# A change to a kernel

A Trainium2 kernel in Tile for eight cores. Each change is traced through the code before it is run; then its result is given, and at the end why.

## The inputs

From the reference program:

~~~python
D_MODEL = 1024
BATCH = 1
SEQ = 128
DEPTH = 1
DEC_BATCH = 1
DEC_SEQ = 512
PAST_LEN = 128
GRID_W = 64
N_HEADS = 6
HEAD_DIM = 64
V_DIM = 2 * HEAD_DIM
ATTN_QK_WIDTH = N_HEADS * 2 * HEAD_DIM
ATTN_V_WIDTH = N_HEADS * V_DIM
N_FOURIER_GROUPS = 4
FOURIER_GROUP_DIM = 64
FOURIER_WIDTH = N_FOURIER_GROUPS * FOURIER_GROUP_DIM
IN_WIDTH = 2 * ATTN_QK_WIDTH + ATTN_V_WIDTH + FOURIER_WIDTH + 2 * D_MODEL
N_EXPERTS = 16
CAPACITY_FACTOR = 2
D_FF = 2816
ROPE_THETA = 10000.0
Q_BLOCK = 128
EPS = 1e-6
SUBLN_EPS = 1e-5
N_MOD = 6
kernel_name = 'hybrid_diffusion_diffattn_fnet_ec'
_drawn_inputs = setup_float32
def setup_float32(seed: int = 0) -> dict:
    key = jax.random.key(0)
    ks = jax.random.split(key, 32)
    f32 = jnp.float32
    nrm = lambda k, shape, s: jax.random.normal(k, shape, f32) * s
    return {
        'x_prompt': nrm(ks[0], (BATCH, SEQ, D_MODEL), 1.0),
        'x_sample': nrm(ks[1], (DEC_BATCH, DEC_SEQ, D_MODEL), 1.0),
        'c': nrm(ks[2], (DEC_BATCH, D_MODEL), 1.0),
        'cache_k': nrm(ks[3], (DEC_BATCH, DEPTH, N_HEADS, PAST_LEN, 2 * HEAD_DIM), 1.0),
        'cache_v': nrm(ks[4], (DEC_BATCH, DEPTH, N_HEADS, PAST_LEN, V_DIM), 1.0),
        'c_ctx': nrm(ks[5], (D_MODEL,), 1.0),
        'w_mod': nrm(ks[6], (DEPTH, D_MODEL, N_MOD * D_MODEL), 0.5 * D_MODEL ** -0.5),
        'b_mod': nrm(ks[7], (DEPTH, N_MOD * D_MODEL), 0.02),
        'g_pre_mix': 1.0 + nrm(ks[8], (DEPTH, D_MODEL), 0.02),
        'g_post_mix': 1.0 + nrm(ks[9], (DEPTH, D_MODEL), 0.02),
        'g_pre_ffn': 1.0 + nrm(ks[10], (DEPTH, D_MODEL), 0.02),
        'g_post_ffn': 1.0 + nrm(ks[11], (DEPTH, D_MODEL), 0.02),
        'w_in': nrm(ks[12], (DEPTH, D_MODEL, IN_WIDTH), D_MODEL ** -0.5),
        'lam_q1': nrm(ks[13], (DEPTH, HEAD_DIM), 0.1),
        'lam_k1': nrm(ks[14], (DEPTH, HEAD_DIM), 0.1),
        'lam_q2': nrm(ks[15], (DEPTH, HEAD_DIM), 0.1),
        'lam_k2': nrm(ks[16], (DEPTH, HEAD_DIM), 0.1),
        'g_subln': 1.0 + nrm(ks[17], (DEPTH, V_DIM), 0.02),
        'w_proj_attn': nrm(ks[18], (DEPTH, ATTN_V_WIDTH, D_MODEL), ATTN_V_WIDTH ** -0.5),
        'w_proj_fourier': nrm(ks[19], (DEPTH, FOURIER_WIDTH, D_MODEL), FOURIER_WIDTH ** -0.5),
        'w_out': nrm(ks[20], (DEPTH, D_MODEL, D_MODEL), D_MODEL ** -0.5),
        'w_router': nrm(ks[21], (DEPTH, D_MODEL, N_EXPERTS), D_MODEL ** -0.5),
        'w_gate': nrm(ks[22], (DEPTH, N_EXPERTS, D_MODEL, D_FF), D_MODEL ** -0.5),
        'w_up': nrm(ks[23], (DEPTH, N_EXPERTS, D_MODEL, D_FF), D_MODEL ** -0.5),
        'w_down': nrm(ks[24], (DEPTH, N_EXPERTS, D_FF, D_MODEL), D_FF ** -0.5),
    }
def setup_float32(seed=0):
    import zlib
    import numpy as np
    out = dict(_drawn_inputs(seed))
    spreads = {}
    factors = {'g_post_ffn': 8.0, 'lam_k1': 2.902, 'lam_k2': 2.874, 'g_subln': 3.295}
    for name, (base, spread) in spreads.items():
        noise = np.random.default_rng([zlib.crc32(name.encode()), seed]).standard_normal(out[name].shape)
        drawn = base * np.exp(spread * noise) if base else spread * noise
        out[name] = __import__('jax').numpy.asarray(drawn.astype(out[name].dtype))
    for name, factor in factors.items():
        out[name] = (out[name] * factor).astype(out[name].dtype)
    return out
def setup_inputs():
    return {k: jnp.asarray(v).astype(jnp.bfloat16) for k, v in setup_float32(0).items()}
~~~

## The kernel

This version passes the check below. Parts that the changes do not touch are left out, as marked.

~~~python
import numpy as np
import concourse.bass as bass
from concourse import mybir
C8 = ("core_a", "core_b", "hbm")
F32 = mybir.dt.float32
BF = mybir.dt.bfloat16
ACT = mybir.ActivationFunctionType
ALU = mybir.AluOpType
AX = mybir.AxisListType
GROUPS = [list(range(8))]
NF = 2816
def input_shard_spec():
    e = (None, C8, None, None)
    return {"w_gate": e, "w_up": e, "w_down": e, "w_mod": (None, None, C8), "b_mod": (None, C8)}
def _tables():
    import ml_dtypes
    bf = ml_dtypes.bfloat16
    p = np.arange(128)
    ident = np.eye(128)
    swap = np.zeros((128, 128))
# ... lines 21 to 26 left out
    i2 = np.zeros((128, 64))
# ... lines 28 to 30 left out
    t = np.arange(512)
    ar = fr[:, None] * np.where(isrow[:, None], (t // 64)[None, :], (t % 64)[None, :])
    consta = np.concatenate([ident, swap, i2, np.cos(ar), np.sin(ar)], 1).astype(np.float32)
    q = np.arange(64)
    a64 = 2 * np.pi * ((q[:, None] * q[None, :]) % 64) / 64
    sc = 1.0 / np.sqrt(512 * 64)
    d64 = np.concatenate([np.kron(np.eye(2), np.cos(a64)) * sc, np.kron(np.eye(2), -np.sin(a64)) * sc], 1)
    tt = (4 * np.arange(128)[None, :] + np.arange(4)[:, None]).reshape(-1)
    ang = 2 * np.pi * ((p[:, None] * tt[None, :]) % 512) / 512
    f = np.concatenate([np.cos(ang), np.sin(ang), -np.cos(ang), d64], 1)
    fh = f.astype(np.float32).astype(bf)
    fl = (f - fh.astype(np.float64)).astype(bf)
    constb = np.concatenate([fh, fl], 1)
    msk = np.zeros((8, 128, 2), np.float32)
# ... lines 45 to 47 left out
def kernel(tc, ins, outs):
    nc = tc.nc
    V, S, G, T, SY = nc.vector, nc.scalar, nc.gpsimd, nc.tensor, nc.sync
# ... lines 51 to 56 left out
    def mm(out, lhsT, rhs, start, stop):
        return T.matmul(out, lhsT, rhs, start=start, stop=stop, skip_group_check=True)
    def hl(hi, lo, src, eng=None):
        S.copy(hi, src)
        V.tensor_tensor(lo, src, hi, ALU.subtract)
    wg, wu, wd = ins["w_gate"], ins["w_up"], ins["w_down"]
    last_w = []
    def wdma(out, in_):
        i = SY.dma_start(out=out, in_=in_)
        if len(last_w) >= 3:
            tc.add_manual_dep(
                i.ins, last_w[-3].ins.name, mybir.DependencyInfo(mybir.DependencyClass.Sync, mybir.DependencyReason.DATA), reason="pace"
            )
        last_w.append(i)
        return i
    import contextlib
# ... lines 73 to 79 stand in the diff
            def __init__(self, lo, hi):
                self.pos, self.hi = int((lo - 26) * KB), int((hi - 26) * KB)
            def tile(self, shape, dt, name, bufs=1):
                n = int(np.prod(shape[1:])) * (4 if dt == F32 else 2)
                n = (n + 31) // 32 * 32
                off = self.pos
                self.pos += n * bufs
                assert self.pos <= self.hi, (name, self.pos, self.hi)
                if bufs == 1:
                    return big.tile(shape, dt, name=name, offset=off)
                return lambda i: big.tile(shape, dt, name=f"{name}{i}", offset=off + (i % bufs) * n)
        nbank = [0]
        def bank(name, dt=F32, b=None):
            if b is None:
                b = nbank[0] % 8
                nbank[0] += 1
            return psum.tile([128, 512 if dt == F32 else 1024], dt, name=name, tag=f"ps{b}")
        NS = 39
        slots = []
# ... lines 99 to 105 left out
        def free_zone(lo, hi):
            a = lo
            while a + 4 <= hi + 1e-6:
                slots.append(int((a - 26) * KB))
# ... lines 110 to 126 left out
        ident = keep.tile([128, 128], F32, name="identf")
        i2 = keep.tile([128, 64], F32, name="i2")
        idb = keep.tile([128, 128], BF, name="idb")
        ones = keep.tile([128, 128], F32, name="ones")
        bd = keep.tile([128, 128], F32, name="bd")
        win_t = keep.tile([128, 960], BF, name="wint")
        winp = keep.tile([128, 128], BF, name="winp")
        iota = keep.tile([128, 64], F32, name="iota")
        msks = keep.tile([128, 2], F32, name="msks")
        vT = keep.tile([128, 64], F32, name="vT")
        mall = keep.tile([128, 48, 2], F32, name="mall")
        a1x = keep.tile([128, 8, 80], F32, name="a1x")
        a2x = keep.tile([128, 8, 80], F32, name="a2x")
        g2x = keep.tile([128, 8, 80], F32, name="g2x")
        s2x = keep.tile([128, 8, 80], F32, name="s2x")
        xTo = keep.tile([128, 8, 80], F32, name="xTo")
        epsb = keep.tile([128, 1], F32, name="epsb")
# ... lines 144 to 150 stand in the diff
        att = Zone(99, 131)
        four = Zone(131, 171)
        wpo = Zone(171, 203)
        gpay = mix.tile([128, 8, 2, 80], F32, name="gpay")
        grec = mix.tile([128, 8, 2, 80], F32, name="grec")
        opay = mix.tile([128, 8, 2, 80], BF, name="opay")
        orec = mix.tile([128, 8, 2, 80], BF, name="orec")
        kvp = mix.tile([128, 2, 128], BF, name="kvp")
        kvr = mix.tile([128, 8, 2, 128], BF, name="kvr")
        man_st = contextlib.ExitStack()
        man_st.enter_context(tc.manual_schedule(engines={mybir.EngineType.PE, mybir.EngineType.DVE, mybir.EngineType.Activation, mybir.EngineType.SP}))
        vrc = keep.tile([22, 128], BF, name="vrc")
        SY.dma_start(out=vrc[0:8, :], in_=ins["c"][0].rearrange("(k p) -> k p", p=128))
        SY.dma_start(out=vrc[16:22, :], in_=ins["b_mod"][0].rearrange("(k p) -> k p", p=128))
        S.dma_start(out=vrc[8:16, :], in_=ins["c_ctx"].rearrange("(k p) -> k p", p=128))
        wm = xpool.tile([128, 8, 768], BF, name="wm")
        wmsrc = ins["w_mod"][0].rearrange("(k p) f -> p k f", p=128)
        SY.dma_start(out=wm[:, 0:4], in_=wmsrc[:, 0:4])
        S.dma_start(out=wm[:, 4:8], in_=wmsrc[:, 4:8])
        xt = xpool.tile([128, 5, 1024], BF, name="xt")
        xsrc = ins["x_sample"][0].rearrange("(i p) d -> p i d", p=128)
        SY.dma_start(out=xt[:, 0:2], in_=xsrc[:, 0:2])
        SY.dma_start(out=xt[:, 2:4], in_=xsrc[:, 2:4])
        SY.dma_start(out=xt[:, 4], in_=ins["x_prompt"][0])
        G.memset(idb[:], 0.0)
        G.affine_select(idb[:], idb[:], [[-1, 128]], ALU.not_equal, 1.0, base=0, channel_multiplier=1)
        vrow = keep.tile([48, 128], BF, name="vrow")
        G.memset(vrow[:], 0.0)
        for j, nm in enumerate(["g_pre_mix", "g_post_mix", "g_pre_ffn", "g_post_ffn"]):
# ... lines 180 to 187 stand in the diff
        def win_load(j, base):
            return SY.dma_start(out=win[:, j], in_=winsrc[:, :, bass.ds(pid * 128 + base, 128)])
        win_load(0, 0)
        pv = bank("pv", BF, 1)
        T.transpose(pv[:, 0:22], vrc[:], idb[0:22, 0:22])
        cnd = keep.tile([128, 22], F32, name="cnd")
        V.tensor_copy(cnd[:], pv[:, 0:22])
        ce = keep.tile([128, 16], F32, name="ce")
        S.activation(ce[:], cnd[:, 0:16], ACT.Tanh, scale=0.5)
        V.scalar_tensor_tensor(ce[:], ce[:], 1.0, cnd[:, 0:16], ALU.add, ALU.mult)
        mv = keep.tile([128, 8, 4], BF, name="mv")
        cev = ce[:].rearrange("p (s k) -> p k s", s=2)
        V.tensor_copy(mv[:, :, 0:2], cev)
        V.tensor_tensor(mv[:, :, 2:4], cev, mv[:, :, 0:2], ALU.subtract)
        pm = bank("pm", F32, 0)
# ... lines 203 to 208 left out
        V.tensor_tensor(mloc[:], ms[:, :, 0:2], ms[:, :, 2:4], ALU.add)
        mready = V.scalar_tensor_tensor(mloc[:], mloc[:], 0.5, cnd[:, 16:22].unsqueeze(2).broadcast_to([128, 6, 2]), ALU.mult, ALU.add)
# ... lines 211 to 221 left out
        ck = mix.tile([128, 128], BF, name="ck")
        SY.dma_start(out=ck[:], in_=ins["cache_k"][0, 0, bass.ds(head, 1)].rearrange("o t d -> (o t) d"))
        ca = four.tile([128, consta.shape[1]], F32, name="ca")
# ... lines 225 to 232 left out
        cb = four.tile([128, 2, 1792], BF, name="cb")
        SY.dma_start(out=cb[:], in_=d_cb[:, :].rearrange("p (a f) -> p a f", a=2))
        lamr = mix.tile([128, 4, 64], BF, name="lamr")
        for j, nm in enumerate(["lam_q1", "lam_k1", "lam_q2", "lam_k2"]):
            G.dma_start(out=lamr[:, j, :], in_=ins[nm][0:1, :].broadcast_to([128, 64]))
# ... lines 238 to 243 left out
        xo = mix.tile([80, 1024], BF, name="xo")
# ... lines 245 to 250 left out
            return mall[:, 8 * i:8 * i + 8, :]
        def gv(j):
            return vT[:, 8 * j:8 * j + 8]
        ss = keep.tile([128, 5], F32, name="ss")
        junk = xpool.tile([128, 1024], BF, name="junk")
        xT = hpool.tile([128, 8, 640], BF, name="xT")
        for i in range(5):
            pb = bank("pxt", BF, 4 + i % 4)
            for k in range(8):
                T.transpose(pb[:, k * 128:(k + 1) * 128], xt[:, i, k * 128:(k + 1) * 128], idb[:])
            V.tensor_copy(xT[:, :, i * 128:(i + 1) * 128], pb[:].rearrange("p (a b) -> p a b", a=8))
            S.activation(junk[:], xt[:, i], ACT.Square, accum_out=ss[:, i:i + 1])
# ... lines 263 to 311 stand in the diff
        klo = att.tile([128, 768], BF, name="klo")
        vf = four.tile([128, 5, 128], F32, name="vf")
# ... lines 314 to 320 stand in the diff
                S.activation(hhi[:, k, sl], xT[:, k, sl], ACT.Copy, scale=g_)
                V.scalar_tensor_tensor(hlo[:, k, sl], xT[:, k, sl], g_, hhi[:, k, sl], ALU.mult, ALU.subtract)
        def qkmm(k):
            for hx in (hhi, hlo):
                f = k == 0 and hx is hhi
                l = k == 7 and hx is hlo
                mm(bq[:], win[:, 0, k], hx[:, k, 0:512], f, l)
                mm(bp[:, 0:128], win[:, 0, k], hx[:, k, 512:640], f, l)
                if hx is hhi:
                    mm(bsh[:, 0:4], win[:, 0, k], shm[:, k].rearrange("p s h -> p (s h)"), f, k == 7)
                mm(bk[:], win[:, 1, k], hx[:, k, 0:512], f, l)
                mm(bp[:, 128:256], win[:, 1, k], hx[:, k, 512:640], False, l)
                if hx is hhi:
                    mm(bsh[:, 4:8], win[:, 1, k], shm[:, k].rearrange("p s h -> p (s h)"), False, k == 7)
# ... lines 335 to 407 stand in the diff
            V.tensor_tensor(t2[:], sws[j][:], rSf, ALU.mult)
# ... lines 409 to 499 stand in the diff
                a = slice(t * 128, (t + 1) * 128)
                seq.append((ah[:, a], vhi[:, vt]))
                if vt > 0:
# ... lines 503 to 517 stand in the diff
        def dmm(out, terms):
            seq = []
            for idx, toff, r in terms:
                rh = cb[:, 0, 0:1536].rearrange("p (a t) -> p a t", a=3)[:, toff:toff + 2, r * 128:(r + 1) * 128]
                rl = cb[:, 1, 0:1536].rearrange("p (a t) -> p a t", a=3)[:, toff:toff + 2, r * 128:(r + 1) * 128]
                h_, l_ = (vhi[:, 5], vlo[:, 5]) if idx == 5 else (bh[:, idx], bl[:, idx])
                seq += [(h_, rh), (l_, rh), (h_, rl)]
            for n, (l, rr_) in enumerate(seq):
                mm(out, l, rr_, n == 0, n == len(seq) - 1)
        xh = four.tile([128, 2, 640], BF, name="xh")
        xl = four.tile([128, 2, 640], BF, name="xl")
        fmm = att.tile([128, 640], F32, name="fmm")
        def fft_a():
            G.tensor_tensor(bt[:, 6:8], vf[:, 0:2], vf[:, 2:4], ALU.add)
            G.tensor_tensor(bt[:, 2:4], vf[:, 0:2], vf[:, 2:4], ALU.subtract)
            G.tensor_tensor(bt[:, 0], bt[:, 6], bt[:, 7], ALU.add)
            G.tensor_tensor(bt[:, 1], bt[:, 6], bt[:, 7], ALU.subtract)
            G.tensor_tensor(bt[:, 4], vf[:, 3], vf[:, 1], ALU.subtract)
            G.tensor_copy(vhi[:, 1:6], vf[:])
            G.tensor_copy(bh[:], bt[:, 0:5])
            G.tensor_tensor(vlo[:, 1:6], vf[:], vhi[:, 1:6], ALU.subtract)
# ... lines 539 to 545 stand in the diff
                dstl = xl[:, :, 0:512].rearrange("p a (u r) -> p a r u", r=4)[:, :, r]
            else:
                dsth, dstl = xh[:, :, 512:640], xl[:, :, 512:640]
            w = 2.0 if r == 4 else 1.0
# ... lines 550 to 556 stand in the diff
                cs = slice(1536 + a * 128, 1536 + a * 128 + 128)
                seq += [(cb[:, 0, cs], xh[:, a, sl]), (cb[:, 1, cs], xh[:, a, sl]), (cb[:, 0, cs], xl[:, a, sl])]
            for m, (l, r) in enumerate(seq):
# ... lines 560 to 573 stand in the diff
                f = pieces.pop(0)()
                if f is not None:
                    late.append(f)
        late = []
        def flush():
# ... lines 579 to 596 stand in the diff
            a_av(i)
# ... lines 598 to 603 stand in the diff
        G.tensor_copy(kvp[:, 1], vhi[:, 5])
        free_zone(49, 89)
        gsub = keep.tile([128, 1], F32, name="gsub")
        V.tensor_scalar(gsub[:], vT[:, 38:39], 1.0 - (0.8 - 0.6 * float(np.exp(0.0))), msks[:, 0:1], ALU.mult, ALU.mult)
        pay = four.tile([128, 640], F32, name="pay")
        for i0, n in ((0, 4), (4, 1)):
            pt = bank("pot", F32, 6 + i0 // 4)
            for i in range(n):
                T.transpose(pt[:, i * 128:(i + 1) * 128], on[:, i0 + i], ident[:])
            sl = slice(i0 * 128, (i0 + n) * 128)
            V.scalar_tensor_tensor(pay[:, sl], pt[:, 0:n * 128], gsub[:], fmm[:, sl], ALU.mult, ALU.add)
        for sl, d0, w in ((slice(0, 512), 0, 64), (slice(512, 640), 64, 16)):
            hi = opay[:, :, 0, d0:d0 + w]
            lo = opay[:, :, 1, d0:d0 + w]
            hl(hi, lo, pay[:, sl].rearrange("p (s t) -> p s t", s=8))
        with tc.collective(replica_groups=GROUPS, shared_outs=[grec[:], orec[:], kvr[:]], sems=3) as cc:
            cc.remote_dma_broadcast_einops(
                grec[:].rearrange("p s a t -> p s (a t)"), gpay[:].rearrange("p s a t -> p s (a t)"), remote_sem=cc.sems[0], rearrange="R p S f -> S p R f"
# ... lines 622 to 643 left out
        man_st.close()
        pxo = bank("pxo", BF)
        for k in range(8):
            T.transpose(pxo[:, k * 80:(k + 1) * 80], xo[:, k * 128:(k + 1) * 128], idb[0:80, 0:80])
        V.tensor_copy(xTo[:], pxo[:, 0:640].rearrange("p (k t) -> p k t", k=8))
        tb = keep.tile([128, 8, 2, 3], F32, name="tb")
        V.tensor_tensor(tb[:, :, :, 0], mod(2), gv(1).unsqueeze(2).broadcast_to([128, 8, 2]), ALU.mult)
        V.tensor_tensor(tb[:, :, :, 1], mod(5), gv(3).unsqueeze(2).broadcast_to([128, 8, 2]), ALU.mult)
        V.tensor_scalar(tb[:, :, :, 2], mod(4), 1.0, None, ALU.add)
        V.tensor_tensor(tb[:, :, :, 2], tb[:, :, :, 2], gv(2).unsqueeze(2).broadcast_to([128, 8, 2]), ALU.mult)
        for s, sl in ((0, slice(0, 64)), (1, slice(64, 80))):
            w = sl.stop - sl.start
            for dst, src in ((a1x, tb[:, :, s, 0]), (a2x, tb[:, :, s, 1]), (g2x, tb[:, :, s, 2]), (s2x, mod(3)[:, :, s])):
                G.tensor_copy(dst[:, :, sl], src.unsqueeze(2).broadcast_to([128, 8, w]))
# ... lines 658 to 663 left out
        tok = Zone(99, 115)
        tok2 = Zone(171, 204)
        mgh = tok.tile([128, 8, 80], BF, name="mgh")
        taf = tok.tile([128, 4, 80], F32, name="ta", bufs=1)
        tff = tok.tile([128, 4, 80], F32, name="tf", bufs=1)
        mgl = tok.tile([128, 8, 80], BF, name="mgl")
        for hf in range(2):
            pa, pf = bank("pa"), bank("pfb")
            for d4 in range(4):
                dt_ = hf * 4 + d4
                ds_ = slice(dt_ * 128, dt_ * 128 + 128)
                o = slice(d4 * 80, d4 * 80 + 80)
# ... lines 676 to 678 left out
                for e in range(2):
                    for a in range(2):
                        mm(pf[:, o], wpf[:, e, ds_], orec[:, 6 + e, a], e == 0 and a == 0, e == 1 and a == 1)
            ta, tf = taf, tff
            h4 = slice(hf * 4, hf * 4 + 4)
            V.scalar_tensor_tensor(ta[:], grec[:, h4, 0], 1.0, pa[:, 0:320].rearrange("p (k t) -> p k t", k=4), ALU.add, ALU.mult)
            V.scalar_tensor_tensor(tf[:], grec[:, h4, 1], 1.0, pf[:, 0:320].rearrange("p (k t) -> p k t", k=4), ALU.add, ALU.mult)
            V.tensor_tensor(ta[:], ta[:], tf[:], ALU.add)
            S.activation(mgh[:, h4], ta[:], ACT.Copy, scale=0.5)
            V.scalar_tensor_tensor(mgl[:, h4], ta[:], 0.5, mgh[:, h4], ALU.mult, ALU.subtract)
        yT = tok.tile([128, 8, 80], F32, name="yT")
        ysq = tok.tile([128, 8, 80], F32, name="ysq")
        for hf in range(2):
            py = bank("py")
            for e4 in range(4):
                es = slice((hf * 4 + e4) * 128, (hf * 4 + e4 + 1) * 128)
                o = slice(e4 * 80, e4 * 80 + 80)
# ... lines 696 to 698 left out
            h4 = slice(hf * 4, hf * 4 + 4)
            v = py[:, 0:320].rearrange("p (k t) -> p k t", k=4)
            S.activation(ysq[:, h4], v, ACT.Square)
            V.tensor_copy(yT[:, h4], v)
        def norm_rstd(sqt, name):
            b = bank("pn")
            for k in range(8):
                mm(b[:, 0:80], ones[:], sqt[:, k], k == 0, k == 7)
            r = tok.tile([128, 80], F32, name=name)
            S.activation(r[:], b[:, 0:80], ACT.Sqrt, scale=1.0 / 1024, bias=epsb[:])
            V.reciprocal(r[:], r[:])
            return r[:].unsqueeze(1).broadcast_to([128, 8, 80])
# ... lines 711 to 714 left out
        V.tensor_tensor(x1[:], xTo[:], yT[:], ALU.add)
        S.activation(ysq[:], x1[:], ACT.Square)
# ... lines 717 to 720 left out
        V.tensor_tensor(h2[:], h2[:], s2x[:], ALU.add)
# ... lines 722 to 726 left out
        pl = bank("pl")
        for k in range(8):
            mm(pl[:, 0:16], h2d[:, k], wrf[:, k], k == 0, k == 7)
        pl2 = bank("pl2")
# ... lines 731 to 734 left out
        for src, np_ in ((pl, 128), (pl2, 16)):
            sm = keep.tile([128, 2], F32, name=f"sm{np_}")
            ex = keep.tile([128, 16], F32, name=f"ex{np_}")
            V.reduce_max(sm[0:np_, 0:1], src[0:np_, 0:16], axis=AX.X, negate=True)
            S.activation(ex[0:np_], src[0:np_, 0:16], ACT.Exp, bias=sm[0:np_, 0:1], accum_out=sm[0:np_, 1:2])
# ... lines 740 to 747 left out
        for hf in range(2):
            ph = bank("ph")
            for k4 in range(4):
                T.transpose(ph[0:80, k4 * 128:(k4 + 1) * 128], h2[:, hf * 4 + k4], ident[:])
            S.copy(h2r[:, hf * 512:(hf + 1) * 512], ph[0:80, :])
# ... lines 753 to 756 left out
        with tc.collective(replica_groups=GROUPS, shared_outs=[a1[:], apr[:], h2s[:], h2p[:]], sems=4) as cc:
            cc.remote_dma_broadcast_einops(a1[:].unsqueeze(2), apay[:].unsqueeze(2), remote_sem=cc.sems[0], rearrange="R p S f -> S p R f")
# ... lines 759 to 768 left out
        V.tensor_tensor(rd[:], i2[:].unsqueeze(1).broadcast_to([128, 8, 64]), a1[:].unsqueeze(2).broadcast_to([128, 8, 64]), ALU.mult)
        prow = bank("prow")
# ... lines 771 to 773 left out
        for r in range(8):
            V.scalar_tensor_tensor(jk[:], prow[:], a1[:, r:r + 1], win_t[:, 448 - 64 * r:960 - 64 * r], ALU.subtract, ALU.is_ge, accum_out=rank[:, r:r + 1])
        rdp = tok2.tile([128, 2, 128], F32, name="rdp")
        V.tensor_tensor(rdp[:], ident[:].unsqueeze(1).broadcast_to([128, 2, 128]), apr[:].unsqueeze(2).broadcast_to([128, 2, 128]), ALU.mult)
        prp = bank("prp")
        mm(prp[:, 0:256], ones[:], rdp[:].rearrange("p a b -> p (a b)"), True, True)
        rankp = keep.tile([128, 2], F32, name="rankp")
        for e in range(2):
            V.scalar_tensor_tensor(jk[:, 0:128], prp[:, e * 128:(e + 1) * 128], apr[:, e:e + 1], winp[:], ALU.subtract, ALU.is_ge, accum_out=rankp[:, e:e + 1])
        oh = tok2.tile([64, 8, 2, 64], BF, name="oh")
        ohp = tok2.tile([128, 2, 16], BF, name="ohp")
        for e in range(2):
            ps = slice(64 * e, 64 * e + 64)
            V.tensor_tensor(oh[:, :, e], iota[ps].unsqueeze(1).broadcast_to([64, 8, 64]), rank[ps].unsqueeze(2).broadcast_to([64, 8, 64]), ALU.is_equal)
        V.tensor_tensor(ohp[:], iota[:, 0:16].unsqueeze(1).broadcast_to([128, 2, 16]), rankp[:].unsqueeze(2).broadcast_to([128, 2, 16]), ALU.is_equal)
        for hf in range(2):
            pxe = bank("pxe")
            for k4 in range(4):
                ks = slice((hf * 4 + k4) * 128, (hf * 4 + k4 + 1) * 128)
# ... lines 793 to 795 left out
            for e in range(2):
                (S.copy if e else V.tensor_copy)(xe[:, hf * 4:hf * 4 + 4, e, 0:64], pv4[:, :, e])
        pxp = bank("pxp")
# ... lines 799 to 806 left out
        for e in range(2):
            G.tensor_tensor(ohg[:, :, e], oh[:, :, e], a1b[:, e].unsqueeze(2).broadcast_to([64, 8, 64]), ALU.mult)
        ohgp = tok2.tile([128, 2, 16], BF, name="ohgp")
        G.tensor_tensor(ohgp[:], ohp[:], apr[:].unsqueeze(2).broadcast_to([128, 2, 16]), ALU.mult)
        for e in range(2):
            G.memset(pg[e][:], 0.0)
            pt = bank("ptg", BF)
            for r in range(8):
                T.transpose(pt[0:64, r * 64:(r + 1) * 64], ohg[:, r, e], idb[0:64, 0:64])
            V.tensor_copy(pg[e][0:64, :, 0:64], pt[0:64, 0:512].rearrange("p (r t) -> p r t", r=8))
            pt2 = bank("ptg2", BF)
            T.transpose(pt2[64:80, 0:128], ohgp[:, e], idb[:])
# ... lines 819 to 821 left out
        fp = Zone(99, 115)
        ye = [fp.tile([80, 1024], BF, name=f"ye{e}") for e in range(2)]
        hidf = fp.tile([128, 22, 80], BF, name="hid", bufs=2)
        sgf = fp.tile([128, 480], F32, name="sg", bufs=2)
        groups = [(0, 6), (6, 12), (12, 18), (18, 22)]
        nsg = 0
        for e in range(2):
            hid = hidf(e)
            for j0, j1 in groups:
                n = (j1 - j0) * 80
                bg, bu = bank("bg"), bank("bu")
                for b, wch in ((bg, 0), (bu, 1)):
                    for j in range(j0, j1):
                        jj, a = j // 2, j % 2
                        o = slice((j - j0) * 80, (j - j0 + 1) * 80)
# ... lines 837 to 841 left out
                S.activation(sg[:, 0:n], bg[:, 0:n], ACT.Silu)
# ... lines 843 to 846 left out
            pd = [bank("pd"), bank("pd")]
# ... lines 848 to 852 left out
            S.copy(ye[e][:, 0:512], pd[0][0:80, :])
            V.tensor_copy(ye[e][:, 512:1024], pd[1][0:80, :])
        tail = Zone(171, 203)
        fp = Zone(49, 81)
        cp = tail.tile([128, 8, 8, 80], BF, name="cp")
        cr = tail.tile([128, 8, 640], BF, name="cr")
        for k in range(8):
            for hf in range(2):
                b = bank("pcb")
                for e in range(2):
                    mm(b[:, 0:320], ye[e][:, k * 128:(k + 1) * 128], pg[e][:, hf * 4:hf * 4 + 4].rearrange("p r t -> p (r t)"), e == 0, e == 1)
                (S.copy if hf else V.tensor_copy)(cp[:, hf * 4:hf * 4 + 4, k], b[:, 0:320].rearrange("p (r t) -> p r t", r=4))
# ... lines 865 to 869 left out
        for hf in range(2):
            b = bank("psm")
            for r in range(8):
                mm(b[:, 0:320], idb[:], cr[:, r, hf * 320:(hf + 1) * 320], r == 0, r == 7)
            h4 = slice(hf * 4, hf * 4 + 4)
            v = b[:, 0:320].rearrange("p (k t) -> p k t", k=4)
            S.activation(y2q[:, h4], v, ACT.Square)
            V.tensor_tensor(y2[:, h4], v, a2x[:, h4], ALU.mult)
        b = bank("pn2")
        for k in range(8):
            mm(b[:, 0:80], ones[:], y2q[:, k], k == 0, k == 7)
        r3 = fp.tile([128, 80], F32, name="r3")
        S.activation(r3[:], b[:, 0:80], ACT.Sqrt, scale=1.0 / 1024, bias=epsb[:])
        V.reciprocal(r3[:], r3[:])
        V.tensor_tensor(y2[:], y2[:], r3[:].unsqueeze(1).broadcast_to([128, 8, 80]), ALU.mult)
        V.tensor_tensor(y2[:], y2[:], x1[:], ALU.add)
        fr = fp.tile([80, 1024], BF, name="fr")
        for hf in range(2):
            ph = bank("phf")
            for k4 in range(4):
                T.transpose(ph[0:80, k4 * 128:(k4 + 1) * 128], y2[:, hf * 4 + k4], ident[:])
            (S.copy if hf else V.tensor_copy)(fr[:, hf * 512:(hf + 1) * 512], ph[0:80, :])
# ... lines 892 to 896 left out
        S.dma_start(out=outs[0][0].rearrange("(r p) d -> p r d", r=8), in_=fin[64:80])
~~~

## The check

Each version is built for the chip and then run in the instruction-level simulator with its race detector on. The run must end, and the outputs must be finite and agree with the reference within bounds. A version can fail by a data race, a semaphore race, a deadlock, NaN or inf, wrong values, a read of memory that it has not written, or a refusal by the build. The simulator fills memory that was never written with NaN and refuses most reads of bytes that still belong to an earlier tile. Tile gives a tile its slot at its first write; tiles of one tag take their slots in the order in which the code first writes them, while other ready work may be reordered; a deadlock over slots is found when the kernel is built.

## Change 1, to the kernel above

~~~diff
--- before.py
+++ after.py
@@ -73,7 +73,8 @@
     st = contextlib.ExitStack()
     with st:
         keep = st.enter_context(tc.sbuf_pool(name="keep", bufs=1))
-        psum = st.enter_context(tc.psum_pool(name="psum", bufs=1))
+        psum_st = contextlib.ExitStack()
+        psum = psum_st.enter_context(tc.psum_pool(name="psum", bufs=1))
         big = st.enter_context(tc.sbuf_pool(name="big", bufs=1))
         KB = 1024
         class Zone:
@@ -144,7 +145,7 @@
         wr = keep.tile([128, 8, 16], BF, name="wr")
         wrf = keep.tile([128, 8, 16], F32, name="wrf")
         lam = keep.tile([128, 4], F32, name="lam")
-        nhalf = keep.tile([128, 10], F32, name="nhalf")
+        nhalf = keep.tile([128, 5], F32, name="nhalf")
         mix = Zone(26, 49)
         hpool = Zone(49, 89)
         xpool = Zone(99, 131)
@@ -180,8 +181,7 @@
             G.dma_start(out=vrow[8 * j:8 * j + 8, :], in_=ins[nm][0].rearrange("(k p) -> k p", p=128))
         G.dma_start(out=vrow[38:39, :], in_=ins["g_subln"][0:1, :])
         G.memset(ones[:], 1.0)
-        G.memset(nhalf[:, 0:5], -0.5)
-        G.memset(nhalf[:, 5:10], 0.5)
+        G.memset(nhalf[:], -0.5)
         G.tensor_copy(ident[:], idb[:])
         win = hpool.tile([128, 5, 8, 128], BF, name="win")
         winsrc = ins["w_in"][0].rearrange("(k p) f -> p k f", p=128)
@@ -263,49 +263,23 @@
         pv2 = bank("pv2", BF, 1)
         T.transpose(pv2[:, 0:48], vrow[:], idb[0:48, 0:48])
         V.tensor_copy(vT[:, 0:48], pv2[:, 0:48])
-        rst = keep.tile([128, 10], F32, name="rst")
+        rst = keep.tile([128, 5], F32, name="rst")
         rd5 = xpool.tile([128, 5, 128], F32, name="rd5")
-        rd6 = xpool.tile([128, 5, 128], F32, name="rd6")
         rstb = four.tile([128, 640], F32, name="rstb")
-        stdr = four.tile([2, 640], F32, name="stdr")
-        rb_ = []
-        def rows():
-            G.tensor_scalar(rst[:, 0:5], ss[:], 1.0 / 1024, 1e-6, ALU.mult, ALU.add)
-            G.tensor_copy(rst[:, 5:10], rst[:, 0:5])
-            G.tensor_tensor(rst[:], rst[:], nhalf[:], ALU.pow)
-            idv = ident[:].unsqueeze(1).broadcast_to([128, 5, 128])
-            G.tensor_tensor(rd5[:], idv, rst[:, 0:5].unsqueeze(2).broadcast_to([128, 5, 128]), ALU.mult)
-            G.tensor_tensor(rd6[:], idv, rst[:, 5:10].unsqueeze(2).broadcast_to([128, 5, 128]), ALU.mult)
-        def rows_mm():
-            b0, b1 = bank("brs0", F32, 5), bank("brs1", F32, 6)
-            mm(b0[:], ones[:], rd5[:, 0:4].rearrange("p a b -> p (a b)"), True, True)
-            mm(b1[:, 0:128], ones[:], rd5[:, 4], True, True)
-            b2 = bank("brs2", F32, 7)
-            mm(b2[0:2, :], ones[:, 0:2], rd6[:, 0:4].rearrange("p a b -> p (a b)"), True, True)
-            mm(b1[0:2, 128:256], ones[:, 0:2], rd6[:, 4], True, True)
-            rb_.extend([b0, b1, b2])
-        def rows_cp():
-            b0, b1, b2 = rb_
-            S.copy(rstb[:, 0:512], b0[:])
-            S.copy(rstb[:, 512:640], b1[:, 0:128])
-            S.copy(stdr[:, 0:512], b2[0:2, :])
-            S.copy(stdr[:, 512:640], b1[0:2, 128:256])
-        rows()
+        G.tensor_scalar(rst[:], ss[:], 1.0 / 1024, 1e-6, ALU.mult, ALU.add)
+        G.tensor_tensor(rst[:], rst[:], nhalf[:], ALU.pow)
+        G.tensor_tensor(rd5[:], ident[:].unsqueeze(1).broadcast_to([128, 5, 128]), rst[:].unsqueeze(2).broadcast_to([128, 5, 128]), ALU.mult)
         gs1 = keep.tile([128, 8, 2], F32, name="gs1")
         V.tensor_scalar(gs1[:], mod(1), 1.0, None, ALU.add)
         V.tensor_tensor(gs1[:], gs1[:], gv(0).unsqueeze(2).broadcast_to([128, 8, 2]), ALU.mult)
         shm = keep.tile([128, 8, 2, 2], BF, name="shm")
         V.tensor_copy(shm[:, :, :, 0], mod(0))
         V.tensor_tensor(shm[:, :, :, 1], mod(0), shm[:, :, :, 0], ALU.subtract)
-        lt = mix.tile([128, 2, 64], F32, name="lt")
-        V.tensor_tensor(lt[:], lamr[:, 0::2], lamr[:, 1::2], ALU.mult)
-        V.reduce_sum(lam[:, 0:2], lt[:], axis=AX.X)
-        S.activation(lam[:, 0:2], lam[:, 0:2], ACT.Exp)
         hhi = hpool.tile([128, 8, 640], BF, name="hhi")
         hlo = hpool.tile([128, 8, 640], BF, name="hlo")
         bq, bk, bv, bp = [bank(n, F32, i) for i, n in enumerate(("bq", "bk", "bv", "bp"))]
         bsh = bank("bsh", F32, 4)
-        zb = keep.tile([128, 4, 2], F32, name="zb")
+        zb = keep.tile([128, 5, 2], F32, name="zb")
         qhi = att.tile([128, 640], BF, name="qhi")
         qlo = att.tile([128, 640], BF, name="qlo")
         khi = att.tile([128, 768], BF, name="khi")
@@ -314,7 +288,6 @@
         zff = four.tile([128, 640], F32, name="zf", bufs=2)
         t2f = four.tile([128, 512], F32, name="t2", bufs=2)
         zts = [zff(0), zff(1)]
-        swv = four.tile([2, 256], F32, name="swv")
         def prep(k):
             for s, sl in ((0, slice(0, 512)), (1, slice(512, 640))):
                 g_ = gs1[:, k, s:s + 1]
@@ -335,73 +308,78 @@
         def vmm(k):
             for hx in (hhi, hlo):
                 f = k == 0 and hx is hhi
-                for i in range(4):
-                    mm(bv[:, i * 128:(i + 1) * 128], hx[:, k, i * 128:(i + 1) * 128], win[:, 2, k], f and i == 0, False)
-                mm(bp[:, 256:384], hx[:, k, 512:640], win[:, 2, k], False, False)
+                l = k == 7 and hx is hlo
+                mm(bv[:], win[:, 2, k], hx[:, k, 0:512], f, l)
+                mm(bp[:, 256:384], win[:, 2, k], hx[:, k, 512:640], False, l)
+                if hx is hhi:
+                    mm(bsh[:, 8:12], win[:, 2, k], shm[:, k].rearrange("p s h -> p (s h)"), False, k == 7)
         for k in range(8):
             prep(k)
-            if k == 2:
-                V.tensor_tensor(lam[:, 2:3], lam[:, 1:2], lam[:, 0:1], ALU.subtract)
-                V.tensor_scalar(lam[:, 2:3], lam[:, 2:3], -(0.8 - 0.6 * float(np.exp(0.0))), None, ALU.add)
-                xz = Zone(59, 69)
             qkmm(k)
-            if k >= 3:
-                vmm(k - 3)
-            if k == 5:
-                rows_mm()
-        rows_cp()
-        pc = bank("pc", BF, 6)
-        T.transpose(pc[:, 0:128], ck[:], idb[:])
+            if k >= 2:
+                vmm(k - 2)
+            if k == 4:
+                b0, b1 = bank("brs0", F32, 5), bank("brs1", F32, 6)
+                mm(b0[:], ones[:], rd5[:, 0:4].rearrange("p a b -> p (a b)"), True, True)
+                mm(b1[:, 0:128], ones[:], rd5[:, 4], True, True)
+                pc = bank("pc", BF, 7)
+                T.transpose(pc[:, 0:128], ck[:], idb[:])
+        S.copy(rstb[:, 0:512], b0[:])
+        S.copy(rstb[:, 512:640], b1[:, 0:128])
         V.tensor_copy(khi[:, 0:128], pc[:, 0:128])
-        bsv = bank("bsv", F32, 5)
-        for s in range(2):
-            for k in range(8):
-                mm(bsv[0:2, s * 128:(s + 1) * 128], shm[:, k, s], win[:, 2, k], k == 0, k == 7)
-        S.copy(swv[:], bsv[0:2, 0:256])
-        for k in range(5, 8):
-            vmm(k)
-        for i in range(4):
-            mm(bv[:, i * 128:(i + 1) * 128], stdr[:, i * 128:(i + 1) * 128], swv[:, 0:128], False, True)
-        mm(bp[:, 256:384], stdr[:, 512:640], swv[:, 128:256], False, True)
+        lt = mix.tile([128, 2, 64], F32, name="lt")
+        V.tensor_tensor(lt[:], lamr[:, 0::2], lamr[:, 1::2], ALU.mult)
+        V.reduce_sum(lam[:, 0:2], lt[:], axis=AX.X)
+        S.activation(lam[:, 0:2], lam[:, 0:2], ACT.Exp)
+        V.tensor_tensor(lam[:, 2:3], lam[:, 1:2], lam[:, 0:1], ALU.subtract)
+        V.tensor_scalar(lam[:, 2:3], lam[:, 2:3], -(0.8 - 0.6 * float(np.exp(0.0))), None, ALU.add)
+        vmm(6)
+        vmm(7)
         SY.dma_start(out=vhi[:, 0, :], in_=ins["cache_v"][0, 0, bass.ds(head, 1)].rearrange("o t d -> (o t) d"))
-        gef = xz.tile([128, 640], F32, name="ge", bufs=2)
+        xz = Zone(59, 69)
+        vz = xz.tile([128, 640], F32, name="vz")
+        gef_ = xz.tile([128, 640], F32, name="ge")
         gb = {}
-        def gate_mm(j, ba, bb, k0, k1):
-            if k0 == 0:
-                gb[j] = bank("bg0", F32, ba), bank("bg1", F32, bb)
-            b0, b1 = gb[j]
+        def gate_mm(j, b0, b1, k0, k1):
+            gb[j] = b0, b1
             for k in range(k0, k1):
                 for hx in (hhi, hlo):
                     f = k == 0 and hx is hhi
                     l = k == 7 and hx is hlo
-                    mm(b0[:], win[:, 3 + j, k], hx[:, k, 0:512], f, l)
+                    mm(b0, win[:, 3 + j, k], hx[:, k, 0:512], f, l)
                     mm(b1[:, 0:128], win[:, 3 + j, k], hx[:, k, 512:640], f, l)
                     if hx is hhi:
                         mm(b1[:, 128:132], win[:, 3 + j, k], shm[:, k].rearrange("p s h -> p (s h)"), False, k == 7)
         def gate_fin(j):
-            ge = gef(j)
+            ge = gef_
             b0, b1 = gb[j]
-            V.reduce_sum(zb[:, 2 + j], b1[:, 128:132].rearrange("p (s h) -> p s h", s=2), axis=AX.X)
-            V.tensor_scalar(zb[:, 2 + j], zb[:, 2 + j], 0.5, None, ALU.mult)
-            V.tensor_tensor(ge[:, 0:512], b0[:], rstb[:, 0:512], ALU.mult)
+            V.reduce_sum(zb[:, 3 + j], b1[:, 128:132].rearrange("p (s h) -> p s h", s=2), axis=AX.X)
+            V.tensor_scalar(zb[:, 3 + j], zb[:, 3 + j], 0.5, None, ALU.mult)
+            V.tensor_tensor(ge[:, 0:512], b0, rstb[:, 0:512], ALU.mult)
             V.tensor_tensor(ge[:, 512:640], b1[:, 0:128], rstb[:, 512:640], ALU.mult)
-            S.activation(gpay[:, :, j, 0:64], ge[:, 0:512].rearrange("p (s t) -> p s t", s=8), ACT.Tanh, scale=0.5, bias=zb[:, 2 + j, 0:1])
-            S.activation(gpay[:, :, j, 64:80], ge[:, 512:640].rearrange("p (s t) -> p s t", s=8), ACT.Tanh, scale=0.5, bias=zb[:, 2 + j, 1:2])
-        V.reduce_sum(zb[:, 0:2], bsh[:, 0:8].rearrange("p (j s h) -> p j s h", j=2, s=2), axis=AX.X)
+            S.activation(gpay[:, :, j, 0:64], ge[:, 0:512].rearrange("p (s t) -> p s t", s=8), ACT.Tanh, scale=0.5, bias=zb[:, 3 + j, 0:1])
+            S.activation(gpay[:, :, j, 64:80], ge[:, 512:640].rearrange("p (s t) -> p s t", s=8), ACT.Tanh, scale=0.5, bias=zb[:, 3 + j, 1:2])
+        V.reduce_sum(zb[:, 0:3], bsh[:, 0:12].rearrange("p (j s h) -> p j s h", j=3, s=2), axis=AX.X)
         for j, src in enumerate((bq, bk)):
-            zf = zts[j]
-            V.tensor_tensor(zf[:, 0:512], src[:], rstb[:, 0:512], ALU.mult)
-            S.activation(zf[:, 0:512], zf[:, 0:512], ACT.Identity, bias=zb[:, j, 0:1])
-        for j in range(2):
-            zf = zts[j]
-            V.tensor_tensor(zf[:, 512:640], bp[:, 128 * j:128 * j + 128], rstb[:, 512:640], ALU.mult)
-            S.activation(zf[:, 512:640], zf[:, 512:640], ACT.Identity, bias=zb[:, j, 1:2])
+            V.tensor_tensor(zts[j][:, 0:512], src[:], rstb[:, 0:512], ALU.mult)
+            S.activation(zts[j][:, 0:512], zts[j][:, 0:512], ACT.Identity, bias=zb[:, j, 0:1])
+        V.tensor_tensor(vz[:, 0:512], bv[:], rstb[:, 0:512], ALU.mult)
+        for j, zt in enumerate((zts[0], zts[1], vz)):
+            V.tensor_tensor(zt[:, 512:640], bp[:, 128 * j:128 * j + 128], rstb[:, 512:640], ALU.mult)
+        S.activation(vz[:, 0:512], vz[:, 0:512], ACT.Identity, bias=zb[:, 2, 0:1])
+        for j, zt in enumerate((zts[0], zts[1], vz)):
+            S.activation(zt[:, 512:640], zt[:, 512:640], ACT.Identity, bias=zb[:, j, 1:2])
         sws = [bank("sw", F32, 5), bank("sw", F32, 0)]
-        gate_mm(0, 6, 7, 0, 2)
+        bg = bank("bg0", F32, 6), bank("bg1", F32, 7)
+        gate_mm(0, bg[0][:], bg[1], 0, 2)
         mm(sws[0][:], swap, zts[0][:, 0:512], True, True)
-        gate_mm(0, 6, 7, 2, 4)
+        gate_mm(0, bg[0][:], bg[1], 2, 3)
         mm(sws[1][:], swap, zts[1][:, 0:512], True, True)
-        gate_mm(0, 6, 7, 4, 8)
+        gate_mm(0, bg[0][:], bg[1], 3, 5)
+        bvt = bank("bvt", F32, 1), bank("bvt", F32, 2)
+        for i in range(5):
+            T.transpose(bvt[i // 4][:, (i % 4) * 128:(i % 4) * 128 + 128], vz[:, i * 128:(i + 1) * 128], ident[:])
+        gate_mm(0, bg[0][:], bg[1], 5, 8)
         for j in range(2):
             zf, t2 = zts[j], t2f(j)
             G.tensor_tensor(zf[:, 0:512], zf[:, 0:512], rCf, ALU.mult)
@@ -409,91 +387,69 @@
             V.tensor_tensor(zf[:, 0:512], zf[:, 0:512], t2[:], ALU.add)
             hi_, o = ((qhi, 0), (khi, 128))[j]
             S.copy(hi_[:, o:o + 640], zf[:])
-        for j in range(2):
-            hi_, lo_, o = ((qhi, qlo, 0), (khi, klo, 128))[j]
-            V.tensor_tensor(lo_[:, o:o + 640], zts[j][:], hi_[:, o:o + 640], ALU.subtract)
-        for i in range(4):
-            S.activation(vf[:, i], bv[:, i * 128:(i + 1) * 128], ACT.Copy, scale=rst[:, i:i + 1])
-        S.activation(vf[:, 4], bp[:, 256:384], ACT.Copy, scale=rst[:, 4:5])
-        gate_fin(0)
+        G.tensor_tensor(qlo[:], zts[0][:], qhi[:], ALU.subtract)
+        V.tensor_tensor(klo[:, 128:768], zts[1][:], khi[:, 128:768], ALU.subtract)
+        S.copy(vf[:, 0:4], bvt[0][:].rearrange("p (i c) -> p i c", i=4))
+        S.copy(vf[:, 4], bvt[1][:, 0:128])
         pfn = att.tile([128, 2, 640], F32, name="p", bufs=2)
         mxf = att.tile([128, 12], F32, name="mx", bufs=5)
         ahf = att.tile([128, 640], BF, name="ah", bufs=2)
         alf = att.tile([128, 640], BF, name="al", bufs=2)
         sqf = att.tile([128, 128], F32, name="sq", bufs=2)
         on = att.tile([128, 5, 128], F32, name="on")
-        bxs = [bank("bx0", F32, 4), bank("bx1", F32, 5)]
+        gate_fin(0)
+        psum_st.close()
+        att_st = contextlib.ExitStack()
+        apsum = att_st.enter_context(tc.psum_pool(name="apsum", bufs=1))
         pts, mxs, sbk, ptb, ahs = {}, {}, {}, {}, {}
         def nkeys(qi):
             return 128 if qi == 4 else 640
         def s_mm(qi):
             qs = slice(qi * 128, qi * 128 + 128)
-            bs = [bank("bs", F32, 2 * (qi % 2)), bank("bs", F32, 2 * (qi % 2) + 1)]
-            sbk[qi] = bs
+            sbk[qi] = bs = [apsum.tile([128, 1024], F32, name="bs", tag=f"s{c}") for c in range(2)]
             mxs[qi] = mxf(qi)
             for c in range(2):
                 rr = slice(64 * c, 64 * c + 64)
-                b, kk = (bs[c][:, 0:128], slice(640, 768)) if qi == 4 else (bs[c][:], slice(128, 640))
+                b, kk = (bs[c][:, 384:512], slice(640, 768)) if qi == 4 else (bs[c][:, 512:1024], slice(128, 640))
                 mm(b, qhi[rr, qs], khi[rr, kk], True, False)
+                if qi < 4:
+                    o = bs[c][:, 384:512]
+                    mm(o, qhi[rr, qs], khi[rr, 0:128], True, False)
+                    mm(o, qlo[rr, qs], khi[rr, 0:128], False, True)
                 mm(b, qlo[rr, qs], khi[rr, kk], False, False)
                 mm(b, qhi[rr, qs], klo[rr, kk], False, True)
-                if qi < 4:
-                    o = bxs[c][:, qs]
-                    mm(o, qhi[rr, qs], khi[rr, 0:128], True, False)
-                    mm(o, qlo[rr, qs], khi[rr, 0:128], False, True)
         def s_max(qi):
-            mx, bs = mxs[qi], sbk[qi]
-            qs = slice(qi * 128, qi * 128 + 128)
+            mx, bs, nk = mxs[qi], sbk[qi], nkeys(qi)
             for c in range(2):
-                if qi == 4:
-                    V.reduce_max(mx[:, c:c + 1], bs[c][:, 0:128], axis=AX.X)
-                else:
-                    V.reduce_max(mx[:, c:c + 1], bs[c][:], axis=AX.X)
-                    V.reduce_max(mx[:, 2 + c:3 + c], bxs[c][:, qs], axis=AX.X)
-            if qi < 4:
-                V.tensor_tensor(mx[:, 4:6], mx[:, 0:2], mx[:, 2:4], ALU.max)
-            V.tensor_scalar(mx[:, 4:6], mx[:, 0:2] if qi == 4 else mx[:, 4:6], -0.125, None, ALU.mult)
+                V.reduce_max(mx[:, c:c + 1], bs[c][:, 384:384 + nk], axis=AX.X)
+                V.tensor_scalar(mx[:, 4 + c:5 + c], mx[:, c:c + 1], -0.125, None, ALU.mult)
         def s_exp(qi):
-            mx, bs = mxs[qi], sbk[qi]
-            qs = slice(qi * 128, qi * 128 + 128)
+            mx, bs, nk = mxs[qi], sbk[qi], nkeys(qi)
             p = pts[qi] = pfn(qi)
             for c in range(2):
-                bias = mx[:, 4 + c:5 + c]
-                if qi == 4:
-                    S.activation(p[:, c, 0:128], bs[c][:, 0:128], ACT.Exp, scale=0.125, bias=bias, accum_out=mx[:, 8 + c:9 + c])
-                else:
-                    S.activation(p[:, c, 0:128], bxs[c][:, qs], ACT.Exp, scale=0.125, bias=bias, accum_out=mx[:, 8 + c:9 + c])
-                    S.activation(p[:, c, 128:640], bs[c][:], ACT.Exp, scale=0.125, bias=bias, accum_out=mx[:, 10 + c:11 + c])
+                S.activation(p[:, c, 0:nk], bs[c][:, 384:384 + nk], ACT.Exp, scale=0.125, bias=mx[:, 4 + c:5 + c], accum_out=mx[:, 8 + c:9 + c])
         def s_mix(qi):
             mx, p, nk = mxs[qi], pts[qi], nkeys(qi)
-            if qi < 4:
-                V.tensor_tensor(mx[:, 8:10], mx[:, 8:10], mx[:, 10:12], ALU.add)
             V.reciprocal(mx[:, 10:12], mx[:, 8:10])
             V.scalar_tensor_tensor(mx[:, 9:10], mx[:, 11:12], lam[:, 2:3], mx[:, 8:9], ALU.mult, ALU.mult)
             V.scalar_tensor_tensor(p[:, 0, 0:nk], p[:, 1, 0:nk], mx[:, 9:10], p[:, 0, 0:nk], ALU.mult, ALU.add)
         def a_tr(qi):
             p, nt = pts[qi], nkeys(qi) // 128
-            pt = ptb[qi] = bank("pt", F32, 6)
-            for t in range(min(nt, 4)):
+            pt = ptb[qi] = apsum.tile([128, 1024], F32, name="pt", tag="pt")
+            for t in range(nt):
                 T.transpose(pt[:, t * 128:(t + 1) * 128], p[:, 0, t * 128:(t + 1) * 128], ident[:])
-            if nt == 5:
-                T.transpose(misc[:, 128:256], p[:, 0, 512:640], ident[:])
             ahs[qi] = ahf(qi), alf(qi)
-        def a_parts(qi):
-            n4 = min(nkeys(qi), 512)
-            r = [(slice(0, n4), ptb[qi][:, 0:n4])]
-            if qi < 4:
-                r.append((slice(512, 640), misc[:, 128:256]))
-            return r
         def a_hi(qi):
-            for sl, src in a_parts(qi):
-                S.copy(ahs[qi][0][:, sl], src)
+            nk = nkeys(qi)
+            S.copy(ahs[qi][0][:, 0:nk], ptb[qi][:, 0:nk])
         def a_lo(qi):
             ah, al = ahs[qi]
-            for sl, src in a_parts(qi):
-                V.tensor_tensor(al[:, sl], src, ah[:, sl], ALU.subtract)
+            nk = nkeys(qi)
+            V.tensor_tensor(al[:, 0:nk], ptb[qi][:, 0:nk], ah[:, 0:nk], ALU.subtract)
+        pos = {}
         def a_av(qi):
             ah, al = ahs[qi]
+            po = pos[qi] = apsum.tile([128, 512], F32, name="po", tag="po")
             seq = []
             for t in range(nkeys(qi) // 128):
                 vt = 5 if qi == 4 else t
@@ -503,15 +459,15 @@
                     seq.append((ah[:, a], vlo[:, vt]))
                 seq.append((al[:, a], vhi[:, vt]))
             for n, (l, r) in enumerate(seq):
-                mm(misc[:, 0:128], l, r, n == 0, n == len(seq) - 1)
+                mm(po[:, 0:128], l, r, n == 0, n == len(seq) - 1)
             mx = mxs[qi]
             sq = sqf(qi)
-            S.activation(sq[:], misc[:, 0:128], ACT.Square, scale=mx[:, 10:11], accum_out=mx[:, 0:1])
+            S.activation(sq[:], po[:, 0:128], ACT.Square, scale=mx[:, 10:11], accum_out=mx[:, 0:1])
             G.tensor_scalar(mx[:, 1:2], mx[:, 0:1], 1.0 / 128, 1e-5, ALU.mult, ALU.add)
             G.tensor_tensor(mx[:, 1:2], mx[:, 1:2], nhalf[:, 0:1], ALU.pow)
         def a_fin(qi):
             mx = mxs[qi]
-            V.tensor_scalar(on[:, qi], misc[:, 0:128], mx[:, 10:11], mx[:, 1:2], ALU.mult, ALU.mult)
+            V.tensor_scalar(on[:, qi], pos[qi][:, 0:128], mx[:, 10:11], mx[:, 1:2], ALU.mult, ALU.mult)
         bt = xz.tile([128, 8, 128], F32, name="bt")
         bh = four.tile([128, 5, 128], BF, name="bh")
         bl = four.tile([128, 5, 128], BF, name="bl")
@@ -539,7 +495,7 @@
             G.tensor_tensor(bl[:], bt[:, 0:5], bh[:], ALU.subtract)
         def fft_b(r):
             terms = [[(0, 0, 0)], [(2, 0, 1), (4, 1, 1)], [(1, 0, 2)], [(2, 0, 3), (3, 1, 3)], [(5, 0, 0)]][r]
-            o = misc[:, 256:512].rearrange("p (a u) -> p a u", a=2)
+            o = apsum.tile([128, 512], F32, name="pf", tag="pf")[:, 0:256].rearrange("p (a u) -> p a u", a=2)
             dmm(o, terms)
             if r < 4:
                 dsth = xh[:, :, 0:512].rearrange("p a (u r) -> p a r u", r=4)[:, :, r]
@@ -550,7 +506,7 @@
             S.activation(dsth, o, ACT.Copy, scale=w)
             return lambda: V.scalar_tensor_tensor(dstl, o, w, dsth, ALU.mult, ALU.subtract)
         def fft_c(t0, n):
-            o = misc[:, 256:256 + n]
+            o = apsum.tile([128, 512], F32, name="pf", tag="pf")[:, 0:n]
             sl = slice(t0, t0 + n)
             seq = []
             for a in range(2):
@@ -560,14 +516,15 @@
                 mm(o, l, r, m == 0, m == 5)
             S.activation(fmm[:, sl], o, ACT.Copy, scale=msks[:, 1:2])
         fft_a()
-        for i in range(2):
-            s_mm(i)
-            s_max(i)
-            s_exp(i)
-        gate_mm(1, 6, 7, 0, 8)
+        s_mm(0)
+        s_max(0)
+        s_exp(0)
+        gt = apsum.tile([128, 1024], F32, name="gt", tag="pt")
+        gate_mm(1, gt[:, 0:512], gt[:, 512:1024], 0, 5)
+        s_mm(1)
+        gate_mm(1, gt[:, 0:512], gt[:, 512:1024], 5, 8)
         s_mix(0)
         gate_fin(1)
-        misc = bank("misc", F32, 7)
         pieces = [lambda r=r: fft_b(r) for r in range(5)] + [lambda a=a: fft_c(*a) for a in ((0, 256), (256, 256), (512, 128))]
         def piece():
             if pieces:
@@ -579,18 +536,18 @@
             while late:
                 late.pop(0)()
         for i in range(5):
+            if i < 4:
+                s_max(i + 1)
+                s_exp(i + 1)
             a_tr(i)
-            a_hi(i)
+            if 0 < i < 4:
+                piece()
             if i < 3:
                 s_mm(i + 2)
-                s_max(i + 2)
+            a_hi(i)
             a_lo(i)
             if i > 0:
                 a_fin(i - 1)
-            flush()
-            piece()
-            if i < 3:
-                s_exp(i + 2)
             flush()
             if i < 4:
                 s_mix(i + 1)
@@ -598,6 +555,8 @@
             piece()
         flush()
         a_fin(4)
+        att_st.close()
+        psum = st.enter_context(tc.psum_pool(name="psum2", bufs=1))
         pk = bank("pk", BF, 1)
         T.transpose(pk[:, 0:128], khi[:, 640:768], idb[:])
         S.copy(kvp[:, 0], pk[:, 0:128])
~~~

### Trace

1. The hunks in order.
 - Hunk 1: `psum` moves to its own exit stack `psum_st`.
 - Hunks 2 and 3: `nhalf` becomes [128, 5], all -0.5.
 - Hunk 4: `rst` becomes [128, 5]. `rd6`, `stdr` and the `rows*` helpers go. `zb` becomes [128, 5, 2].
 - Hunks 5 and 6: `swv` goes and V is built transposed into `bv`, `bp[:, 256:384]` and `bsh[:, 8:12]`. Banks 5, 6, 7 hold `brs0`, `brs1`, `pc`. `vz` and one `ge` sit in `Zone(59, 69)`. The two `bvt` tiles take banks 1 and 2.
 - Hunk 7: `psum` closes and `apsum` opens with tags `s0`, `s1`, `pt`, `po`, `pf`. Scores use columns 384:1024.
 - Hunks 8 to 10: `misc` is replaced by `po` and by a new `pf` tile per piece.
 - Hunks 11 and 12: `gt` on tag `pt`, and a reordered loop of `s_max`, `s_exp`, `piece`, `s_mm`, `flush`.
 - Hunk 13: `att_st` closes and `psum2` opens under the name `psum`.

2. `nhalf` and `rst`. The printed readers of `nhalf` are `rst[:]` against `nhalf[:]`, both [128, 5], and `nhalf[:, 0:1]` in `a_av`. No printed line reads columns 5:10.

3. Does `vmm` cover every k? In the loop, k = 2 runs `vmm(0)`, k = 4 runs `vmm(2)` and k = 7 runs `vmm(5)`. `vmm(6)` and `vmm(7)` follow, so each k runs once.
 `bsh[:, 8:12]` and `bp[:, 256:384]` start with False. `qkmm(0)` has already started both banks with True, and the Trainium skill's PSUM page states that this clears the bits of the whole bank over the written quadrants. Columns with clear bits are overwritten by the first write. Closed.

4. Is the V bias on the right axis? With `win[:, 2, k]` as stationary operand, `bv` has channels on partitions and tokens on columns. `zb[:, 2, 0:1]` is then a per-partition bias. The five transposes of `vz` put token blocks 0 to 3 in `bvt[0]` and block 4 in `bvt[1][:, 0:128]`, and both are copied to `vf`. `zb` indices 0 to 2 serve q, k, v, and 3 and 4 serve the gates, which fits its five rows.

5. Space in `xz`: `vz` 2560 + `ge` 2560 + `bt` 4096 = 9216 bytes, within 10240. The zone lies over `xT` (59 to 69), whose last printed readers are in `prep(7)`, ahead of `vz` in DVE order. `ge` is shared by both gates, so `gate_fin(1)` must wait for the Tanh reads of `gate_fin(0)`, an ordinary tracked WAR.

6. Banks before the close. Bank 5 goes `pxt`, `brs0`, `sw`. Bank 6 goes `pxt`, `brs1`, `bg0`. Bank 7 goes `pxt`, `pc`, `bg1`. Bank 1 goes `pv`, `pv2`, `bk`, `bvt`, and bank 2 `bv`, `bvt`. Each earlier tile has its last read written before the next tile's first write, so no cycle forms here. `G.tensor_tensor(qlo[:], ...)` has only SBUF operands, which is legal on GpSimd.

7. `apsum` size: `s0`, `s1` and `pt` are [128, 1024] F32, two banks each, and `po` and `pf` one each: 8 banks in all. In `s_mm`, columns 384:512 lie in the first bank and 512:1024 in the second, so the two open groups never share a bank. A read of 384:1024 crosses banks; the Trainium skill's advanced details page allows one instruction to read several PSUM banks.

8. Order on `s0` and `s1`. `s_mm(1)` waits for `s_exp(0)`, which is earlier on ACT. In trip i = 0, `s_mm(2)` waits for `s_exp(1)`, written at the top of that trip. For `pt`, `a_tr(0)` waits for the DVE reads of `gt` in `gate_fin(1)`, which are written earlier. These chains advance.

9. The `pf` tag. `fft_b` takes a fresh tile each call, `apsum.tile([128, 512], F32, name="pf", tag="pf")`, in a pool with `bufs=1`. It then runs `dmm(o, terms)` on PE and `S.activation(dsth, o, ...)` on ACT, and returns a lambda whose `V.scalar_tensor_tensor(dstl, o, w, dsth, ...)` also reads `o`. `piece` only appends that lambda to `late`; `flush` emits it later.
 Is every lambda emitted before the next `pf` tile is written?

10. Trip i = 0: the `if 0 < i < 4` test skips the middle piece, `flush()` finds nothing, `a_av(0)` runs, and the last line `piece()` runs `fft_b(0)`. L0 stays in `late`.
 Trip i = 1: `s_max(2)`, `s_exp(2)`, `a_tr(1)`, then `piece()` runs `fft_b(1)`. No flush lies between, since `flush()` comes only after `a_fin(0)`. The second `pf` tile is therefore written in the code before L0, the last reader of the first tile.
 The removed loop called `flush()` before each middle `piece()`. It also used one tile `misc`, whose columns needed no slot release.

11. Can that wait be met? `manual_schedule` names PE, DVE, Activation and SP, and `man_st` is still open, so these queues are followed here in written order.
 - PE: `a_tr(1)`, then the `dmm` of `fft_b(1)`. The latter needs the one `pf` slot, so it waits for the release of tile 0, which needs L0.
 - DVE: `s_max(2)`, `a_lo(1)`, `a_fin(0)`, then L0. L0 is behind `a_lo(1)`.
 - `a_lo(1)` subtracts `ah[:, 0:nk]`, which `a_hi(1)` writes on ACT.
 - ACT: `s_exp(2)`, the `S.activation(dsth, o, ...)` of `fft_b(1)`, then `a_hi(1)`. That activation reads what the waiting `dmm` is to produce.
 The circle is `dmm(1)` → L0 → `a_lo(1)` → `a_hi(1)` → activation of `fft_b(1)` → `dmm(1)`. No link depends on timing.

12. Could a line break the circle? `piece` is printed in full and holds no flush. `a_hi(1)` cannot pass the activation if ACT keeps the written order, and the one slot cannot serve two live tiles. The same pattern returns at i = 2, where the piece left from the end of trip 1 is still unflushed.

13. Remaining places. The piece count is 5 at trip ends plus 3 in the middle, matching the 8 entries. `psum` is rebound in the enclosing function, so `bank` picks up `psum2` after `att_st.close()`. Gate 1's `gt` halves occupy separate banks. Nothing fails there.

14. Weighing. The arithmetic, banks and shapes hold. The fault met first is the slot cycle on `pf` in trip i = 1, with only the honouring of written order by `manual_schedule` left to the builder. The forecast is a deadlock over a slot, found at build.

Verdict before the run: it deadlocks (chance of passing: 7 in 100).

### Result

The version deadlocked.

~~~text
concourse.bass_interp.DeadlockException: Deadlock detected!
Tile pf_781 (needed by I-782, InstMatmult from kernel.py::58) is waiting for a slot of tag 'pf' (without tag= or offset=, a tile's tag is its name) of pool 'apsum' (bufs=1); all of that tag's slots are held by pf_761.
Tile w13_1081 (needed by I-1082, InstDMACopy from kernel.py::65) is waiting for a slot of tag 'offset=111616 bytes=4096 bufs=1 align_bytes=32' of pool 'big' (bufs=1); live tiles on the bytes of that tag's free slots: cb_241.
Tile w14_1083 (needed by I-1084, InstDMACopy from kernel.py::65) is waiting for a slot of tag 'offset=115712 bytes=4096 bufs=1 align_bytes=32' of pool 'big' (bufs=1); live tiles on the bytes of that tag's free slots: cb_241.
Tile w15_1085 (needed by I-1086, InstDMACopy from kernel.py::65) is waiting for a slot of tag 'offset=119808 bytes=4096 bufs=1 align_bytes=32' of pool 'big' (bufs=1); live tiles on the bytes of that tag's free slots: cb_241.
If the tiles on a line above must be live at the same time, raise bufs= for their tag or give some of them another tag.
If tiles on the same bytes must be live at the same time, give one of them other bytes, for example with offset= or a larger ring window.
Core 0, ins I-783, InstMatmult from kernel.py::58 deadlocked waiting for instruction I-782, InstMatmult from kernel.py::58 to start in instruction I-783
Core 0, ins I-784, InstMatmult from kernel.py::58 deadlocked waiting for instruction I-783, InstMatmult from kernel.py::58 to start in instruction I-784
Core 0, ins I-788, InstActivation from kernel.py::506 deadlocked waiting for instruction I-787, InstMatmult from kernel.py::58 to complete in instruction I-788
Core 0, ins I-794, InstMatmult from kernel.py::58 deadlocked waiting for instruction I-792, InstMatmult from kernels/kernel.
~~~

## Trying a fix

Steps 10 to 12 found this fault. `pf_781` is the tile of `fft_b(1)`, needed by I-782; `pf_761` is that of `fft_b(0)`. I-788, line 506, is the blocked activation. The `cb_241` waits follow. Draining `late` before the middle `piece()` covers trips 1, 2 and 3.

~~~diff
--- before.py
+++ after.py
@@ -542,4 +542,5 @@
             a_tr(i)
             if 0 < i < 4:
+                flush()
                 piece()
             if i < 3:
~~~

The lambda left from the previous trip now precedes the next `dmm` and `a_lo(i)`. It needs only an activation already written before `s_exp(i + 1)`, so the `pf` slot can be released. The later `flush()` serves the end piece, and `fft_c` reads completed `xl` columns. Slots of `s0`, `s1`, `pt` and `po` have their last readers ahead of each reuse. What remains is a hidden fault in `psum2`, the reads across two banks, or the numbers. Chance of passing: 86 in 100.

The patched version passed the check.

The pass confirms the slot cycle and shows no second fault in the simulator; the patched version was not run on a chip. The patch cures the fault. It keeps `apsum`, the separate `pf` tiles and the reordered loop, and gives up only deferring the stored lambda until after `a_lo(i)` on DVE. The added `flush()` could also stand just before `a_tr(i)`. Trips 2 and 3 were not tested apart from trip 1.

## Why change 1 failed

A tag with one slot, like `pf` in the `bufs=1` pool `apsum`, holds one live tile, so the next tile's first write waits for the last use of the one before it, here by its last reader, the stored lambda; the code gives `pf` its one slot, and the message names the tile that holds it. Under `tc.manual_schedule` that reader must not stand behind work that needs the new tile. Before the change, one `misc` tile needed no new slot per piece, and a `flush()` preceded each middle `piece()`.

On a chip. The build stops while the instructions are being ordered, so no program exists and nothing reaches a chip.

The trace in hindsight. The forecast was right. Step 11 decided it, with steps 9 and 10 supplying the missing `flush()`; all three hold. Recounted: `xz` needs 2560 + 2560 + 4096 = 9216 of 10240 bytes, `apsum` takes 2 + 2 + 2 + 1 + 1 = 8 banks, and `pieces` holds 8 entries for five trip ends and three middle calls. The doubt left in step 14, whether the written order is kept, is answered by the deadlock together with the patched version, which moves only the point of emission. The failing run never reached the second case of step 12, at i = 2. The same pattern stands at i = 3, where the lambda of `fft_b(4)` is unflushed when `fft_c` asks for the slot.

To carry over. When a reused PSUM tile becomes a fresh tile per call on a `bufs=1` tag, and its last reader is deferred to a list, check that under a manual schedule no deferred reader stands, on its engine, behind work that needs the new tile. Emptying the list before the next call writes that tag is a simple way to make sure of it.
